# Four transformer layers with streamed weights split into high and low parts

A Trainium2 kernel in raw Bass, and a series of changes to it. Each change is traced through the code, then its result is given.

Weights stream through four-slot rings: SP loads `w_raw`, ACT casts it into `w_hi`, Pool subtracts to get `w_lo`, and PE multiplies each unit with `three`. The semaphores `w_loaded`, `w_hi_ready`, `w_lo_ready` and `unit_done` pass each slot around that ring; `w_loaded` counts 16 for each load of its slot, the others count units. Activations follow the same split: ACT writes `mvh`, DVE writes `mvl`, and `mv_hi` and `mv_lo` count those writes, apart from the `p_in` tiles, which `p_hi` and `p_lo` count. ACT also writes squares into the four-slot `sq`, PE sums them into bank `STAT`, and DVE turns the sums into a scale that PE spreads into bank `BCAST`. Projections use the four `LIN` banks under `bank_free`, while `a_out`, `b_mix_out` and the products of `down` use all eight banks in the order of `BACK`.

## The inputs

The reference program's inputs, by name, type and shape:

~~~text
x: float32 [1, 512, 1024]
p: float32 [2, 1, 512, 256]
g_pre_mix: float32 [2, 1024]
w_in: float32 [2, 1024, 2304]
lam_q1: float32 [2, 32]
lam_k1: float32 [2, 32]
lam_q2: float32 [2, 32]
lam_k2: float32 [2, 32]
g_diff_sub: float32 [2, 64]
gmlp_ln_g: float32 [2, 256]
gmlp_ln_b: float32 [2, 256]
w_spatial: float32 [2, 4, 128, 128]
b_spatial: float32 [2, 4, 128]
swa_sinks: float32 [2, 6]
w_out: float32 [2, 1024, 1024]
g_post_mix: float32 [2, 1024]
g_pre_ffn: float32 [2, 1024]
w_ffn_in: float32 [2, 1024, 5632]
w_ffn_out: float32 [2, 2816, 1024]
g_post_ffn: float32 [2, 1024]
w_ple_up: float32 [2, 256, 1024]
w_ple_gate: float32 [2, 1024, 1024]
g_ple_gate: float32 [2, 1024]
g_ple_post: float32 [2, 1024]
ffn_pre_norm_2: float32 [2, 1024]
ffn_pre_w_gate_2: float32 [2, 1024, 2816]
ffn_pre_w_up_2: float32 [2, 1024, 2816]
ffn_pre_w_down_2: float32 [2, 2816, 1024]
mix_norm_2: float32 [2, 1024]
ab_w_in_2: float32 [1, 1024, 3584]
ab_w_out_2: float32 [1, 1024, 1024]
gla_w_in_2: float32 [1, 1024, 3088]
gla_w_a2_2: float32 [1, 16, 512]
gla_b_a_2: float32 [1, 512]
gla_w_out_2: float32 [1, 1024, 1024]
ffn_post_norm_2: float32 [2, 1024]
ffn_post_w_gate_2: float32 [2, 1024, 2816]
ffn_post_w_up_2: float32 [2, 1024, 2816]
ffn_post_w_down_2: float32 [2, 2816, 1024]
final_norm_2: float32 [1024]
~~~

## The kernel

This version passes the check below. Parts that the changes do not touch are left out, as marked.

~~~python
import math
from contextlib import ExitStack
import numpy as np
import concourse.bass as bass
from concourse import mybir
F32 = mybir.dt.float32
F32R = mybir.dt.float32r
I32 = mybir.dt.int32
ACT = mybir.ActivationFunctionType
ALU = mybir.AluOpType
AX = mybir.AxisListType
P = 128
D = 1024
S = 512
KT = D // P
TB = S // P
EPS = 1e-6
NEG = -1e30
FT = 2816 // P
LAYERS = 2
RING = 4
UNIT = 8 * P
DIFF_H, SWA_H, DIL_H, RET_H, GLA_H = 6, 6, 8, 4, 4
GLA_CHUNK = 64
GLA_DV = 256
AQ, AK, AV, BU, BV, CQ, CK, CV = 0, 3, 6, 9, 11, 13, 16, 17
RQ, RK, RV, RG, DQ, DK, DV = 0, 4, 8, 12, 16, 20, 24
GQ, GK, GV, GR, GA = 0, 4, 8, 16, 24
STAT, BCAST = 0, 1
LIN = (2, 3, 4, 5)
BACK = (2, 0, 1, 6, 7, 3, 4, 5)
def slopes():
    k = np.arange(1, 13, dtype=np.float32)
    s = np.exp2(-8.0 * k / 12)
    return s[6:], s[:6]
def linears():
    out = []
    for l in range(LAYERS):
        out += [(f"a_in{l}", 18, 18, 8), (f"a_out{l}", 8, 0, 10), (f"a_ffn_in{l}", 2 * FT, 2 * FT, 8),
                (f"a_ffn_out{l}", FT, 0, FT), (f"a_ple_up{l}", 2, 8, 0), (f"a_gate{l}", 8, 8, 8)]
    for l in range(LAYERS):
        n, cat = ((28, 8), (25, 4))[l]
        out += [(f"b_pre_in{l}", 2 * FT, 2 * FT, 8), (f"b_pre_out{l}", FT, 0, FT),
                (f"b_mix_in{l}", n, n, 8), (f"b_mix_out{l}", 8, 0, cat),
                (f"b_post_in{l}", 2 * FT, 2 * FT, 8), (f"b_post_out{l}", FT, 0, FT)]
    return out
class Linear:
    def __init__(self, n, u0, e0, m0, moving):
        self.n, self.u0, self.e0, self.m0, self.moving = n, u0, e0, m0, moving
def plan():
    u, e, m, out = 0, len(LIN), 0, {}
    for name, n, banks, moving in linears():
        out[name] = Linear(n, u, e, m, moving)
        u, e, m = u + n, e + banks, m + moving
    return out, u
def column_layout():
    at, n = {}, 0
    for name in ("a_pre", "a_post", "a_pre_ffn", "a_post_ffn", "a_gate", "a_ple", "b_pre", "b_mix", "b_post"):
        for l in range(LAYERS):
            at[f"{name}{l}"] = n
            n += 8
# ... lines 62 to 71 left out
def program(nc, x_in, p_in, weights, cols_in, gmlp_in, dist_in, ident_in, rot_in, rotary_in,
# ... lines 73 to 75 left out
    with ExitStack() as ctx:
        def sb(name, shape, dt=F32):
            return ctx.enter_context(nc.sbuf_tensor(name, shape, dt))
        def sem(name):
            return ctx.enter_context(nc.semaphore(name))
# ... lines 81 to 111 left out
        banks = [ctx.enter_context(nc.psum_tensor(f"bank{i}", [P, 512], F32)) for i in range(8)]
# ... lines 113 to 146 left out
        def ge(eng, s, v):
            if not isinstance(v, int) or v > 0:
                eng.wait_ge(s, v)
        def unit_loop(eng, n, body, tail=0):
            head = (n - tail) % RING
            for i in range(head):
                body(0, i)
            turns = (n - tail - head) // RING
            if turns:
                with eng.Fori(0, turns) as t:
                    for j in range(RING):
                        body(t, head + j)
            for i in range(n - tail, n):
                body(0, i)
        class Chain:
            def __init__(self, eng, s):
                self.eng, self.s, self.n = eng, s, 0
            def __call__(self, ins):
                ins.then_inc(self.s, 1)
                self.n += 1
                self.eng.wait_ge(self.s, self.n)
        def col(name, k=0, n=1):
            return cols[:, col_at[name] + k:col_at[name] + k + n]
# ... lines 170 to 172 left out
        def tok(tile, tb, c0, n):
            return big[:, tile, tb * P + c0:tb * P + c0 + n]
        def state(n, h):
            return y[:, 2 * (n % 2) + h // 2, (h % 2) * GLA_DV:(h % 2 + 1) * GLA_DV]
# ... lines 177 to 226 left out
            def __init__(self, pairs, heads, comps, tile0, item0, pair0, block0):
                self.pairs, self.heads, self.comps, self.tile0 = pairs, heads, comps, tile0
                self.item0, self.pair0, self.block0 = item0, pair0, block0
                self.tiles = heads // 2
            def stat(self, t, c):
                q = self.pairs[t]
                return 2 * (t % 4) + c if self.comps == 2 else 8 * (q.qb % 2) + q.h
            def steps(self):
                return len(self.pairs) + 7
            def due(self, t, lag):
                q = t - lag
                if q >= 0 and (q + 1) % self.heads == 0 and q < len(self.pairs):
                    return q // self.heads
                return None
# ... lines 241 to 255 left out
        DIFF_ATT, SWA_ATT, DIL_ATT = (atts[0], atts[2]), (atts[1], atts[3]), atts[4]
        GLA_BLOCK0 = b0
        VT = {"a0": ([AV, AV + 1, AV + 2, BV, BV + 1, CV], 0), "a1": ([AV, AV + 1, AV + 2, BV, BV + 1, CV], 6),
              "b0": ([RV + i for i in range(4)] + [DV + i for i in range(4)], 12),
              "b1": ([GV + i for i in range(8)], 20)}
        NORM = {}
# ... lines 262 to 268 left out
        XR = {}
# ... lines 270 to 272 left out
        XIN = {"a_in1": "a_ple0", "b_pre_in0": "a_ple1", "b_pre_in1": "b_post0"}
# ... lines 274 to 276 left out
        XIN = {k: XR[v] for k, v in XIN.items()}
        FFN = {n: FT * i for i, n in enumerate(("a_ffn_in0", "a_ffn_in1", "b_pre_in0", "b_post_in0", "b_pre_in1",
# ... lines 279 to 281 left out
        def _(sp):
            def load(u, slot):
                return sp.dma_start(w_raw[:, slot, :], weights[bass.ds(u, 1), :, :].rearrange("u p n -> p (u n)"))
# ... lines 285 to 287 left out
            with sp.Fori(0, turns) as t:
                for j in range(RING):
                    sp.wait_ge(w_lo_ready, t * RING + j + 1)
                    load(t * RING + RING + j, j).then_inc(w_loaded[j], 16)
            for u in range(RING + turns * RING, UNITS):
                sp.wait_ge(w_lo_ready, u - RING + 1)
                load(u, u % RING).then_inc(w_loaded[u % RING], 16)
            sp.wait_ge(y_ready, 8)
# ... lines 296 to 298 left out
        def _(pool):
            def split(u, slot):
                pool.wait_ge(w_hi_ready, u + 1)
                nc.gpsimd.tensor_tensor(w_lo[:, slot, :], w_raw[:, slot, :], w_hi[:, slot, :].bitcast(F32),
                                        ALU.subtract).then_inc(w_lo_ready, 1)
            done = [0]
            def splits(until):
                u0 = done[0]
                turns = (until - u0) // RING
                if turns:
                    with pool.Fori(0, turns) as t:
                        for j in range(RING):
                            split(t * RING + u0 + j, (u0 + j) % RING)
                for u in range(u0 + turns * RING, until):
                    split(u, u % RING)
                done[0] = until
            def mask(dst, src, factor):
                nc.gpsimd.tensor_scalar(dst, src, factor, None, ALU.mult).then_inc(keys_masked, 1)
            for l in range(LAYERS):
                a, out = lin[f"a_in{l}"], lin[f"a_out{l}"]
                for i in range(DIFF_H // 2):
                    splits(a.u0 + 8 + 3 * i)
                    pool.wait_ge(bank_free, a.e0 + AK + i + 1)
                    pool.wait_ge(sq_used, 8 * (NORM[f"a_in{l}"] + 1))
                    for c in range(4):
                        mask(diff_keys[4 * i + c], big[:, AK + i, :], col("diff_rows", 4 * i + c))
                splits(out.u0 + 4)
                pool.wait_ge(bank_free, a.e0 + CK + 1)
                pool.wait_ge(scores_done, DIFF_ATT[l].item0 + 48)
                for h in range(SWA_H):
                    mask(swa_keys[h], big[:, CK, :], col("swa_rows", h))
            splits(lin["b_mix_out0"].u0 + 4)
            pool.wait_ge(ret_scores, TB * RET_H)
            pool.wait_ge(rotated, 16)
            for h in range(DIL_H):
                mask(big[:, RQ + h, :], big[:, DK + h // 2, :], col("dil_rows", h % 2))
            splits(UNITS)
        @block.scalar
        def _(act):
            chain = Chain(act, act_chain)
            def weight_hi(slot, loads):
                act.wait_ge(w_loaded[slot], loads)
                nc.scalar.activation(w_hi[:, slot, :], w_raw[:, slot, :], ACT.Copy).then_inc(w_hi_ready, 1)
            def after_unit(L, t, s):
                act.wait_ge(unit_done, t * RING + L.u0 + s + 1)
                loads = (L.u0 + s + RING) // RING + 1
                weight_hi((L.u0 + s) % RING, t * 16 + 16 * loads)
            def plain_units(L):
                unit_loop(act, L.n, lambda t, s: after_unit(L, t, s))
            def square(norm, k, src):
                ge(act, sq_used, 8 * norm + k - 3)
                nc.scalar.activation(sq[:, k % 4, :], src, ACT.Square).then_inc(sq_ready, 1)
            def moving_from_x(name, gain):
                L = lin[name]
                gate = name.startswith("a_gate")
                ge(act, unit_done, L.u0 - 2 if gate else L.u0)
                for k in range(KT):
                    if gate and k == 4:
                        act.wait_ge(unit_done, L.u0)
                    if name in XIN:
                        act.wait_ge(x_ready, XIN[name] + k + 1)
                    else:
                        act.wait_ge(x_loaded, 16)
                    nc.scalar.activation(mvh[:, k, :], x[:, k, :], ACT.Copy, scale=col(gain, k)).then_inc(mv_hi, 1)
                    square(NORM[name], k, x[:, k, :])
            def ffn_in(name):
                L, f0 = lin[name], FFN[name]
                def body(t, s):
                    after_unit(L, t, s)
                    if s % 2 == 0:
                        act.wait_ge(bank_free, t * RING + L.e0 + s + 1)
                        ring = (s // 2) % 2
                        nc.scalar.activation(s1[:, ring, :], g1[:, ring, :], ACT.Silu).then_inc(silu_done, 1)
                unit_loop(act, L.n, body)
            def ffn_out(name, in_name, tail=0):
                L, f0 = lin[name], FFN[in_name]
                def cast(t, s):
                    act.wait_ge(hidden_ready, t * RING + f0 + s + 1)
                    src = big[:, bass.ds(t * RING + s, 1), :].rearrange("p a b -> p (a b)")
                    nc.scalar.activation(mvh[:, s % 4, :], src, ACT.Copy).then_inc(mv_hi, 1)
                act.wait_ge(unit_done, L.u0)
                for f in range(4):
                    cast(0, f)
                if name[0] == "a":
                    l = int(name[-1])
                    act.wait_ge(p_loaded, 16 * (l + 1))
                    nc.scalar.activation(mvh[:, 4:6, :], y[:, 0:2, :], ACT.Copy).then_inc(p_hi, 1)
                def body(t, s):
                    after_unit(L, t, s)
                    cast(t, s + 4)
# ... lines 389 to 391 left out
            def emit(block_n, b, bank, tile0, tiles, scale):
                act.wait_ge(ot_done, block_n + 1)
                src = bank[:, 0:tiles * P].rearrange("p (a b) -> p a b", b=P)
                dst = mvh[:, tile0:tile0 + tiles, b * P:(b + 1) * P]
                if scale is None:
                    nc.scalar.activation(dst, src, ACT.Copy).then_inc(mv_hi, 1)
                else:
                    nc.scalar.activation(dst, src, ACT.Copy, scale=scale).then_inc(mv_hi, 1)
# ... lines 400 to 435 left out
            def transposed_values(key):
                tiles, n0 = VT[key]
                for i, m in enumerate(tiles):
                    act.wait_ge(vt_done, n0 + i + 1)
                    nc.scalar.activation(big[:, m, :], banks[6 + i % 2][:, :], ACT.Copy).then_inc(vt_copied, 1)
            def emit_gated(n, tile0, tiles, b):
                act.wait_ge(gated_ready, n + 1)
                src = (scr[:, 8:10, :] if tiles == 8 else gtmp[:, b % 2:b % 2 + 1, :]).rearrange(
                    "p a (b c) -> p (a b) c", c=P)
                nc.scalar.activation(mvh[:, tile0:tile0 + tiles, b * P:(b + 1) * P], src,
                                     ACT.Copy).then_inc(mv_hi, 1)
            def gla():
                act.wait_ge(bank_free, lin["b_mix_in1"].e0 + 25)
                for m in range(8):
                    chain(nc.scalar.activation(big[:, GR + m, :], big[:, GR + m, :], ACT.Silu))
# ... lines 451 to 472 left out
            for u in range(RING):
                weight_hi(u, 16)
            act.wait_ge(consts, 48)
            for l in range(LAYERS):
                moving_from_x(f"a_in{l}", f"a_pre{l}")
                act.dma_start(tab[:, 1280:2560], dist_in).then_inc(tables, 16)
                act.dma_start(tab[:, 0:1280], gmlp_in[l]).then_inc(tables, 16)
                plain_units(lin[f"a_in{l}"])
                transposed_values(f"a{l}")
                act.wait_ge(lam_sum, l + 1)
                nc.scalar.activation(lam_s[:, 2:4], lam_s[:, 0:2], ACT.Exp).then_inc(lam_exp, 1)
                attention(DIFF_ATT[l])
                for g in range(2):
                    act.wait_ge(gated_ready, 2 * l + g + 1)
                    nc.scalar.activation(mvh[:, 3 + g, :], gtmp[:, g, :], ACT.Copy).then_inc(mv_hi, 1)
                attention(SWA_ATT[l])
                L = lin[f"a_out{l}"]
                for i in range(8):
                    after_unit(L, 0, i)
                    nc.scalar.activation(y[:, i, :], banks[BACK[i]][:, :], ACT.Copy)
                    square(NORM[f"a_out{l}"], i, banks[BACK[i]][:, :])
                moving_from_x(f"a_ffn_in{l}", f"a_pre_ffn{l}")
                act.dma_start(y[:, 0:2, :], p_in[l]).then_inc(p_loaded, 16)
                ffn_in(f"a_ffn_in{l}")
                ffn_out(f"a_ffn_out{l}", f"a_ffn_in{l}")
                act.wait_ge(p_lo, l + 1)
                for n in range(8):
                    nc.scalar.activation(y[:, n, :], banks[BACK[n]][:, :], ACT.Copy)
                    square(NORM[f"a_ffn_out{l}"], n, banks[BACK[n]][:, :])
                moving_from_x(f"a_gate{l}", f"a_gate{l}")
                plain_units(lin[f"a_ple_up{l}"])
                L = lin[f"a_gate{l}"]
                for i in range(8):
                    after_unit(L, 0, i)
                    act.wait_ge(bank_free, L.e0 + i + 1)
                    nc.scalar.activation(s1[:, i % 2, :], g1[:, i % 2, :], ACT.Sigmoid).then_inc(gate_sig, 1)
                    if i:
                        act.wait_ge(z_ready, 8 * l + i)
                        square(NORM[f"a_ple{l}"], i - 1, y[:, i - 1, :])
                act.wait_ge(z_ready, 8 * l + 8)
                square(NORM[f"a_ple{l}"], 7, y[:, 7, :])
            for l in range(LAYERS):
                moving_from_x(f"b_pre_in{l}", f"b_pre{l}")
                if l == 0:
                    act.dma_start(tab[:, :], ret_dil_in).then_inc(tables, 16)
                    act.dma_start(y[:, 0:4, :], rotary_in).then_inc(tables, 16)
                else:
                    act.dma_start(tab[:, 0:256], gla_in).then_inc(tables, 16)
                    act.dma_start(tab[0:33, 256:768], wa2_in).then_inc(tables, 16)
                ffn_in(f"b_pre_in{l}")
                ffn_out(f"b_pre_out{l}", f"b_pre_in{l}")
                moving_from_x(f"b_mix_in{l}", f"b_mix{l}")
                plain_units(lin[f"b_mix_in{l}"])
                if l == 0:
                    act.wait_ge(bank_free, lin["b_mix_in0"].e0 + 28)
                    for h in range(RET_H):
                        chain(nc.scalar.activation(big[:, RG + h, :], big[:, RG + h, :], ACT.Silu))
                    transposed_values("b0")
                    for b in range(TB):
                        emit_gated(2 * LAYERS + b, 0, 4, b)
                    attention(DIL_ATT)
# ... lines 534 to 543 left out
        def _(dve):
            chain = Chain(dve, dve_chain)
            def rsqrt(out, src, scale, n):
# ... lines 547 to 551 left out
                for _ in range(3):
# ... lines 553 to 555 left out
                    chain(nc.vector.scalar_tensor_tensor(out=out, in0=t, scalar=1.5, in1=out,
                                                         op0=ALU.add, op1=ALU.mult))
            def rstd_diag(norm):
                dve.wait_ge(sq_used, 8 * (norm + 1))
                rsqrt(sm_y[:, 0:TB], banks[STAT][:, 0:TB], 1.0 / D, TB)
                nc.vector.tensor_tensor(diag[:, :, :], ident[:, :].unsqueeze(1).broadcast_to([P, TB, P]),
                                        sm_y[:, 0:TB].unsqueeze(2).broadcast_to([P, TB, P]),
                                        ALU.mult).then_inc(diag_ready, 1)
            def rstd_spread(norm):
                dve.wait_ge(bcast_done, norm + 1)
                chain(nc.vector.tensor_copy(rstd_b[:, :], banks[BCAST][:, :]))
            def rstd(norm):
                rstd_diag(norm)
                rstd_spread(norm)
            def enter(name, gain, update=None):
                L = lin[name]
                for k in range(KT + 1):
                    if update is not None and k < KT:
                        update(k)
                    if k:
                        dve.wait_ge(mv_hi, L.m0 + k)
                        nc.vector.scalar_tensor_tensor(out=mvl[:, k - 1, :], in0=x[:, k - 1, :],
                                                       scalar=col(gain, k - 1), in1=mvh[:, k - 1, :].bitcast(F32),
                                                       op0=ALU.mult, op1=ALU.subtract).then_inc(mv_lo, 1)
            def post(gain):
                def update(k):
# ... lines 582 to 595 left out
            def add_down(L):
                def update(k):
                    if k == 0:
                        dve.wait_ge(unit_done, L.u0 + FT)
                    nc.vector.scalar_tensor_tensor(out=x[:, k, :], in0=banks[BACK[k]][:, :], scalar=0.5,
                                                   in1=x[:, k, :], op0=ALU.mult, op1=ALU.add).then_inc(x_ready, 1)
                return update
            def add_mix(L):
                def update(k):
                    dve.wait_ge(unit_done, L.u0 + k + 1)
                    nc.vector.tensor_tensor(x[:, k, :], banks[BACK[k]][:, :], x[:, k, :],
                                            ALU.add).then_inc(x_ready, 1)
                return update
            def project(name):
                L = lin[name]
                def body(t, s):
                    dve.wait_ge(unit_done, t * RING + L.u0 + s + 1)
                    dst = big[:, bass.ds(t * RING + s, 1), :].rearrange("p a b -> p (a b)")
                    nc.vector.tensor_tensor(dst, banks[LIN[s % 4]][:, :], rstd_b[:, :], ALU.mult).then_inc(bank_free, 1)
                unit_loop(dve, L.n, body)
            def ffn_in(name):
                L, f0 = lin[name], FFN[name]
                def body(t, s):
                    ring = (s // 2) % 2
                    dve.wait_ge(unit_done, t * RING + L.u0 + s + 1)
                    dst = (g1 if s % 2 == 0 else u1)[:, ring, :]
                    nc.vector.tensor_tensor(dst, banks[LIN[s % 4]][:, :], rstd_b[:, :], ALU.mult).then_inc(bank_free, 1)
                    if s % 2:
                        dve.wait_ge(silu_done, t * 2 + f0 + s // 2 + 1)
                        dve.wait_ge(bank_free, t * RING + L.e0 + s + 1)
                        dst = big[:, bass.ds(t * 2 + s // 2, 1), :].rearrange("p a b -> p (a b)")
                        nc.vector.tensor_tensor(dst, s1[:, ring, :], u1[:, ring, :], ALU.mult).then_inc(hidden_ready, 1)
                unit_loop(dve, L.n, body)
            def ffn_out(name):
                L = lin[name]
                def body(t, s):
                    dve.wait_ge(mv_hi, t * RING + L.m0 + s + 1)
                    src = big[:, bass.ds(t * RING + s, 1), :].rearrange("p a b -> p (a b)")
                    nc.vector.tensor_tensor(mvl[:, s % 4, :], src, mvh[:, s % 4, :].bitcast(F32),
                                            ALU.subtract).then_inc(mv_lo, 1)
                for f in range(4):
                    body(0, f)
# ... lines 638 to 646 left out
            def emit(m0, block_n, b, bank, tile0, tiles, scale):
                dve.wait_ge(mv_hi, m0 + 1)
                src = bank[:, 0:tiles * P].rearrange("p (a b) -> p a b", b=P)
                at = (slice(None), slice(tile0, tile0 + tiles), slice(b * P, (b + 1) * P))
                if scale is None:
                    nc.vector.tensor_tensor(mvl[at], src, mvh[at].bitcast(F32), ALU.subtract).then_inc(mv_lo, 1)
                else:
                    nc.vector.scalar_tensor_tensor(out=mvl[at], in0=src, scalar=scale, in1=mvh[at].bitcast(F32),
                                                   op0=ALU.mult, op1=ALU.subtract).then_inc(mv_lo, 1)
            def attention(a, m0):
                n, H = len(a.pairs), a.heads
# ... lines 658 to 711 left out
            def lam(l):
                init = 0.8 - 0.6 * math.exp(-0.3 * l)
                v = col(f"lam{l}", 0, 128).rearrange("p (a b c) -> p a b c", b=2, c=32)
                prod = onorm[:, 0, 0:64].rearrange("p (a c) -> p a c", c=32)
                chain(nc.vector.tensor_tensor(prod, v[:, :, 0, :], v[:, :, 1, :], ALU.mult))
                nc.vector.reduce_sum(lam_s[:, 0:2], prod, AX.X).then_inc(lam_sum, 1)
                dve.wait_ge(lam_exp, l + 1)
                chain(nc.vector.tensor_tensor(lam_s[:, 5:6], lam_s[:, 3:4], lam_s[:, 2:3], ALU.subtract))
                chain(nc.vector.tensor_scalar(lam_s[:, 4:5], lam_s[:, 5:6], -init, None, ALU.add))
                chain(nc.vector.tensor_scalar(neg_sinks, col(f"sinks{l}", 0, SWA_H), -1.0, None, ALU.mult))
                chain(nc.vector.tensor_scalar(col(f"g_sub{l}"), col(f"g_sub{l}"), 1.0 - init, None, ALU.mult))
            def gmlp(l, m0):
# ... lines 724 to 750 left out
                for g in range(2):
                    dve.wait_ge(mv_hi, m0 + g + 1)
                    nc.vector.tensor_tensor(mvl[:, 3 + g, :], gtmp[:, g, :], mvh[:, 3 + g, :].bitcast(F32),
                                            ALU.subtract).then_inc(mv_lo, 1)
            def head_norm(src, dst, heads, width):
                for h in range(heads):
                    chain(nc.vector.bn_stats(stats6[:, 6 * h:6 * h + 6], src(h)))
                for h in range(heads):
                    chain(nc.vector.bn_aggr(mean_var[:, 2 * h:2 * h + 2], stats6[:, 6 * h:6 * h + 6]))
                rsqrt(sm_y[:, 0:heads], mean_var[:, 1:2 * heads:2], 1.0, heads)
                for h in range(heads):
                    last = nc.vector.tensor_scalar(dst(h), src(h), mean_var[:, 2 * h:2 * h + 1], sm_y[:, h:h + 1],
                                                   ALU.subtract, ALU.mult)
                last.then_inc(onorm_ready, 1)
            def rotary():
                tiles = [(RQ + i, 0) for i in range(8)] + [(DQ + i, 1) for i in range(8)]
                for i, (m, kind) in enumerate(tiles):
                    dve.wait_ge(rot_done, i + 1)
                    chain(nc.vector.tensor_tensor(scr[:, i % 2, :], banks[i % 4][:, :], y[:, 2 * kind + 1, :], ALU.mult))
                    chain(nc.vector.tensor_tensor(big[:, m, :], big[:, m, :], y[:, 2 * kind, :], ALU.mult))
                    nc.vector.tensor_tensor(big[:, m, :], big[:, m, :], scr[:, i % 2, :], ALU.add).then_inc(rotated, 1)
            def retention(m0):
# ... lines 773 to 782 left out
                for b in range(TB + 1):
# ... lines 784 to 789 left out
                    if b:
                        gated(b - 1, m0, [banks[4 + b - 1]], RG, gtmp[:, (b - 1) % 2:(b - 1) % 2 + 1, :], RET_BLOCK0,
                              2 * LAYERS)
            def gated(b, m0, src, gate, dst, block0, g0):
                n = 4 * len(src)
                dve.wait_ge(ot_done, block0 + b + 1)
# ... lines 796 to 804 left out
                nc.vector.tensor_tensor(mvl[at], dst.rearrange("p a (b c) -> p (a b) c", c=P),
                                        mvh[at].bitcast(F32), ALU.subtract).then_inc(mv_lo, 1)
            def gla(m0):
                nc.vector.memset(big[32:33, GA, :], 1.0).then_inc(alow_ready, 1)
# ... lines 809 to 831 left out
                for b in range(TB):
# ... lines 833 to 852 left out
                    if b:
                        gated(b - 1, m0, [banks[4 + 2 * ((b - 1) % 2)], banks[5 + 2 * ((b - 1) % 2)]], GR,
                              scr[:, 8:10, :], GLA_BLOCK0, 2 * LAYERS + TB)
                dve.wait_ge(mv_lo, m0 + TB - 1)
                gated(TB - 1, m0, [banks[6], banks[7]], GR, scr[:, 8:10, :], GLA_BLOCK0, 2 * LAYERS + TB)
            nc.vector.memset(ones[:, :], 1.0).then_inc(ones_set, 1)
            nc.vector.memset(small[:, :], 0.0).then_inc(bank_free, len(LIN))
            dve.wait_ge(consts, 48)
            dve.wait_ge(x_loaded, 16)
            update = None
            n_tables = 0
            for l in range(LAYERS):
# ... lines 865 to 881 left out
                for n in range(4):
                    if n == 0:
                        dve.wait_ge(unit_done, up.u0 + 1)
                    nc.vector.tensor_copy(big[:, n, :], banks[LIN[n]][:, :]).then_inc(bank_free, 1)
                rstd_spread(NORM[f"a_ffn_out{l}"])
                add = post(f"a_post_ffn{l}")
                def update(k):
                    add(k)
                    if k == 1:
                        dve.wait_ge(unit_done, up.u0 + 2)
                        for n in range(4):
                            nc.vector.tensor_copy(big[:, 4 + n, :], banks[LIN[n]][:, :]).then_inc(bank_free, 1)
                enter(f"a_gate{l}", f"a_gate{l}", update)
                rstd(NORM[f"a_gate{l}"])
                L = lin[f"a_gate{l}"]
                for i in range(9):
                    if i < 8:
                        dve.wait_ge(unit_done, L.u0 + i + 1)
                        nc.vector.tensor_tensor(g1[:, i % 2, :], banks[LIN[i % 4]][:, :], rstd_b[:, :],
                                                ALU.mult).then_inc(bank_free, 1)
                    if i:
                        dve.wait_ge(gate_sig, 8 * l + i)
# ... lines 904 to 907 left out
            for l in range(LAYERS):
# ... lines 909 to 915 left out
                m0 = lin[f"b_mix_out{l}"].m0
                dve.wait_ge(tables, 16 * (6 + 2 * l))
                if l == 0:
                    dve.wait_ge(bank_free, lin["b_mix_in0"].e0 + 28)
                    rotary()
                    retention(m0)
                    dve.wait_ge(vt_copied, 20)
                    attention(DIL_ATT, m0 + TB)
                else:
                    dve.wait_ge(bank_free, lin["b_mix_in1"].e0 + 25)
                    gla(m0)
                L = lin[f"b_mix_out{l}"]
                enter(f"b_post_in{l}", f"b_post{l}", add_mix(L))
                rstd(NORM[f"b_post_in{l}"])
                ffn_in(f"b_post_in{l}")
                ffn_out(f"b_post_out{l}")
                update = add_down(lin[f"b_post_out{l}"])
            for k in range(KT):
                update(k)
            rstd(NORM["final"])
            for k in range(KT):
                nc.vector.scalar_tensor_tensor(out=y[:, k, :], in0=x[:, k, :], scalar=col("final", k),
                                               in1=rstd_b[:, :], op0=ALU.mult, op1=ALU.mult).then_inc(y_ready, 1)
        @block.tensor
        def _(pe):
            def three(bank, slot, tile, k, first, last):
                hi, lo = w_hi[:, slot, tile * P:(tile + 1) * P], w_lo[:, slot, tile * P:(tile + 1) * P]
                nc.tensor.matmul(bank[:, :], hi, mvh[:, k, :], start=first, stop=False)
                nc.tensor.matmul(bank[:, :], hi, mvl[:, k, :], start=False, stop=False)
                return nc.tensor.matmul(bank[:, :], lo, mvh[:, k, :], start=False, stop=last)
            def wide(name, norm=None):
                L = lin[name]
                back = [f"a_out{l}" for l in range(LAYERS)] + [f"b_mix_out{l}" for l in range(LAYERS)]
                def body(t, s, first=False):
                    slot = (L.u0 + s) % RING
                    pe.wait_ge(w_lo_ready, t * RING + L.u0 + s + 1)
                    bank = banks[BACK[s] if name in back else LIN[s % 4]]
                    if name not in back:
                        pe.wait_ge(bank_free, t * RING + L.e0 + s - 3)
                    for k in range(8):
                        if first:
                            pe.wait_ge(mv_lo, L.m0 + k + 1)
                        last = three(bank, slot, k, k, k == 0, k == 7)
                        if first and k < 7:
                            sum_squares(norm, k)
                    last.then_inc(unit_done, 1)
                return L, body
            def sum_squares(norm, k):
                pe.wait_ge(sq_ready, 8 * norm + k + 1)
                for b in range(TB):
                    last = nc.tensor.matmul(banks[STAT][:, b:b + 1], sq[:, k % 4, b * P:(b + 1) * P],
                                            ones[:, 0:1], start=(k == 0 and b == 0), stop=(k == 7),
                                            skip_group_check=True)
                last.then_inc(sq_used, 1)
            def stats(norm):
                pe.wait_ge(sq_ready, 8 * norm + 2)
                for k in range(KT):
                    sum_squares(norm, k)
            def spread(norm):
                pe.wait_ge(diag_ready, norm + 1)
                nc.tensor.matmul(banks[BCAST][:, :], ones[:, :], diag[:, :, :].rearrange("p a b -> p (a b)"),
                                 start=True, stop=True).then_inc(bcast_done, 1)
            def from_x(name, norm):
                L, body = wide(name, norm)
                body(0, 0, True)
                sum_squares(norm, KT - 1)
                spread(norm)
                body(0, 1)
                rest(L, body, 2)
            def rest(L, body, done):
                head = (L.n - done) % RING
                for i in range(done, done + head):
                    body(0, i)
                turns = (L.n - done - head) // RING
                if turns:
                    with pe.Fori(0, turns) as t:
                        for j in range(RING):
                            body(t, done + head + j)
            def from_cat(name):
                L, body = wide(name)
                pe.wait_ge(mv_lo, L.m0 + L.moving)
                return L, body
            def down(name):
                L = lin[name]
                def body(t, s, first=False):
                    slot = (L.u0 + s) % RING
                    pe.wait_ge(w_lo_ready, t * RING + L.u0 + s + 1)
                    pe.wait_ge(mv_lo, t * RING + L.m0 + s + 1)
                    for n in range(8):
                        if first and BACK[n] in LIN:
                            pe.wait_ge(bank_free, L.e0 - 3 + LIN.index(BACK[n]))
                        last = three(banks[BACK[n]], slot, n, s % 4, first, s == FT - 1)
                    last.then_inc(unit_done, 1)
                body(0, 0, True)
                body(0, 1)
                with pe.Fori(0, (FT - 6) // RING) as t:
                    for j in range(RING):
                        body(t, 2 + j)
                for f in range(FT - 4, FT):
                    body(0, f)
            def ple_unit(l, n0):
                L = lin[f"a_ple_up{l}"]
                i = n0 // 4
                pe.wait_ge(w_lo_ready, L.u0 + i + 1)
                pe.wait_ge(p_lo, l + 1)
                for n in range(4):
                    pe.wait_ge(bank_free, L.e0 + n0 + n - 3)
                    for k in range(2):
                        last = three(banks[LIN[n]], (L.u0 + i) % RING, 2 * n + k, 4 + k, k == 0, k == 1)
                last.then_inc(unit_done, 1)
            def transpose_values(key):
                tiles, n0 = VT[key]
                for i, m in enumerate(tiles):
                    ge(pe, vt_copied, n0 + i - 1)
                    for b in range(TB):
                        last = nc.tensor.transpose(banks[6 + i % 2][:, b * P:(b + 1) * P],
                                                   big[:, m, b * P:(b + 1) * P], ident[:, :])
                    last.then_inc(vt_done, 1)
            def attention(a):
                n, H = len(a.pairs), a.heads
                def scores(t):
                    q = a.pairs[t]
                    ge(pe, scores_scaled, a.item0 + a.comps * (t - 1))
                    if q.qb == 0:
                        pe.wait_ge(keys_masked, a.keys0 + q.masked)
                    for c, (lhs, rhs) in enumerate(q.parts):
                        nc.tensor.matmul(banks[2 * (t % 2) + c][:, 0:q.nkb * P], lhs, rhs, start=True,
                                         stop=True).then_inc(scores_done, 1)
                scores(0)
                for t in range(a.steps()):
# ... lines 1046 to 1061 left out
                    if 2 <= t <= n + 1:
# ... lines 1063 to 1065 left out
                        if q.h == 0 and q.qb >= 2:
                            pe.wait_ge(mv_lo, a.m0 + q.qb - 1)
                        for kb in range(q.nkb):
                            last = nc.tensor.matmul(banks[6 + q.qb % 2][:, q.h * 64:(q.h + 1) * 64],
# ... lines 1070 to 1075 left out
            def transpose_out(block_n, dst, tiles, src):
                pe.wait_ge(onorm_ready, block_n + 1)
                for m in range(tiles):
                    last = nc.tensor.transpose(dst[m // 4][:, (m % 4) * P:(m % 4 + 1) * P],
                                               src[:, m // 4, (m % 4) * P:(m % 4 + 1) * P], ident[:, :])
                last.then_inc(ot_done, 1)
            def gmlp(l):
                pe.wait_ge(vn_ready, l + 1)
                for g in range(4):
                    p0 = 64 * (g % 2)
                    for b in range(TB):
                        last = nc.tensor.matmul(banks[g // 2][p0:p0 + 64, b * P:(b + 1) * P],
                                                tok(BV + g // 2, b, p0, 64), tab[:, 512 + g * P:512 + (g + 1) * P],
                                                start=True, stop=True)
                    if g % 2:
                        last.then_inc(mixed_done, 1)
            def rotary():
                tiles = [(RQ + i, 0) for i in range(8)] + [(DQ + i, 1) for i in range(8)]
                for i, (m, kind) in enumerate(tiles):
                    ge(pe, rotated, i - 3)
                    nc.tensor.matmul(banks[i % 4][:, :], rot[:, kind, :], big[:, m, :], start=True,
                                     stop=True).then_inc(rot_done, 1)
            def retention():
                pe.wait_ge(rotated, 16)
                for h in range(RET_H + 1):
                    if h < RET_H:
                        for jt in range(TB):
                            i = TB * h + jt
                            ge(pe, ret_decayed, i - 3)
                            nc.tensor.matmul(banks[i % 4][:, 0:S - jt * P], big[:, RK + h, jt * P:(jt + 1) * P],
                                             big[:, RQ + h, jt * P:S], start=True, stop=True).then_inc(ret_scores, 1)
                    if h:
                        r = h - 1
# ... lines 1109 to 1117 left out
            def gla():
                pe.wait_ge(alow_ready, 1)
                for b in range(TB):
                    nc.tensor.matmul(banks[b][:, :], big[0:33, GA, b * P:(b + 1) * P], tab[0:33, 256:768],
                                     start=True, stop=True).then_inc(z_done, 1)
                pe.wait_ge(log_a, TB)
                for h in range(GLA_H):
# ... lines 1125 to 1144 left out
                for b in range(TB + 1):
                    if b < TB:
                        for n in (2 * b, 2 * b + 1):
# ... lines 1148 to 1151 left out
                            for h in range(GLA_H):
                                nc.tensor.matmul(banks[2 * (n % 2) + h // 2][:, (h % 2) * GLA_DV:(h % 2 + 1) * GLA_DV],
                                                 y[p0:p0 + 64, 4 + h, b * P:(b + 1) * P],
                                                 big[p0:p0 + 64, GV + 2 * h:GV + 2 * h + 2, b * P:(b + 1) * P],
                                                 start=True, stop=True).then_inc(kv_done, 1)
                        if b >= 2:
                            pe.wait_ge(gated_ready, 2 * LAYERS + TB + b - 1)
# ... lines 1159 to 1179 left out
            for l in range(LAYERS):
                from_x(f"a_in{l}", NORM[f"a_in{l}"])
                pe.wait_ge(bank_free, lin[f"a_in{l}"].e0 + 18)
                transpose_values(f"a{l}")
                pe.wait_ge(vt_copied, 6 * (l + 1))
# ... lines 1185 to 1203 left out
            for l in range(LAYERS):
                from_x(f"b_pre_in{l}", NORM[f"b_pre_in{l}"])
                down(f"b_pre_out{l}")
                from_x(f"b_mix_in{l}", NORM[f"b_mix_in{l}"])
                pe.wait_ge(bank_free, lin[f"b_mix_in{l}"].e0 + lin[f"b_mix_in{l}"].n)
                pe.wait_ge(tables, 16 * (6 + 2 * l))
                if l == 0:
# ... lines 1211 to 1227 left out
def tiles_of(w):
    k, n = w.shape
    return w.reshape(k // P, P, n // P, P).transpose(2, 1, 0, 3).reshape(n // P, P, k)
def weight_units(i):
    out = []
    def ffn(gate, up, down):
        g, u = tiles_of(gate), tiles_of(up)
        out.append(np.stack([g, u], axis=1).reshape(-1, P, UNIT))
        out.append(down.reshape(FT, P, D))
# ... lines 1237 to 1258 left out
def column_table(i):
    at, n = column_layout()
    t = np.zeros((P, n), np.float32)
    for l in range(LAYERS):
# ... lines 1263 to 1266 left out
        t[:, at[f"g_sub{l}"]] = np.tile(i["g_diff_sub"][l], 2)
# ... lines 1268 to 1281 left out
def gmlp_table(i):
    out = []
    for l in range(LAYERS):
        w = i["w_spatial"][l].transpose(2, 0, 1).reshape(P, 4 * P)
        bias = np.repeat(i["b_spatial"][l].reshape(2, 2, 1, P), 64, axis=2).reshape(2, P, P)
        out.append(np.concatenate([np.tile(i["gmlp_ln_g"][l], (P, 1)), np.tile(i["gmlp_ln_b"][l], (P, 1)), w,
                                   bias.transpose(1, 0, 2).reshape(P, 2 * P)], axis=1))
    return np.ascontiguousarray(np.stack(out))
# ... lines 1290 to 1321 left out
def kernel(**inputs):
# ... lines 1323 to 1336 left out
    args = [nc.dram_tensor(f"in_{k}", a.shape, mybir.dt.from_np(a.dtype), kind="ExternalInput").ap()
            for k, a in arrays.items()]
    out = nc.dram_tensor("out_y", (P, KT, S), F32, kind="ExternalOutput").ap()
# ... lines 1340 to 1344 left out
~~~

## The check

Each version is built for the chip and then run in the instruction-level simulator with its race detector on. The run must end, and the outputs must be finite and agree with the reference within bounds. A version can fail by a data race (a PSUM bank conflict among them), a semaphore race, a deadlock, NaN or inf, wrong values, a read of memory that it has not written, or a refusal by the build. The simulator fills memory that was never written with NaN and refuses most reads of bytes that still belong to an earlier tile.

## Change 1, to the kernel above

~~~diff
--- before.py
+++ after.py
@@ -353,8 +353,8 @@
                 gate = name.startswith("a_gate")
                 ge(act, unit_done, L.u0 - 2 if gate else L.u0)
                 for k in range(KT):
-                    if gate and k == 4:
-                        act.wait_ge(unit_done, L.u0)
+                    if gate and k in (1, 4):
+                        after_unit(lin[f"a_ple_up{name[-1]}"], 0, k // 4)
                     if name in XIN:
                         act.wait_ge(x_ready, XIN[name] + k + 1)
                     else:
@@ -500,7 +500,6 @@
                     nc.scalar.activation(y[:, n, :], banks[BACK[n]][:, :], ACT.Copy)
                     square(NORM[f"a_ffn_out{l}"], n, banks[BACK[n]][:, :])
                 moving_from_x(f"a_gate{l}", f"a_gate{l}")
-                plain_units(lin[f"a_ple_up{l}"])
                 L = lin[f"a_gate{l}"]
                 for i in range(8):
                     after_unit(L, 0, i)
~~~

The change makes the scalar engine refill the weight slots of the two a_ple_up units inside moving_from_x, at k = 1 and k = 4, and drops the later plain_units call. Two things are to be checked: whether the unit_done wait at k = 1 can be met before the gate's later mv_hi increments, and whether each a_ple_up unit gets exactly one weight_hi, with its own slot and load count.

`linears()` puts 18, 8, 44 and 22 units first, so `a_ple_up0` is units 92 and 93 and `a_gate0` starts at 94. At k = 1, `k // 4` is 0 and ACT waits for `unit_done` 93. DVE places `dve.wait_ge(unit_done, up.u0 + 1)` ahead of `enter`, and its `update(1)` waits for `up.u0 + 2` ahead of the first `dve.wait_ge(mv_hi, L.m0 + k)`. Both units therefore finish before any gate `mv_hi` is consumed, and the wait at k = 1 is met. The wait at k = 4 is for 94, the same count as the removed line, so `mvh` tiles 4 and 5 stay guarded.

For unit 92, `after_unit` gives slot 0 and (92 + 4) // 4 + 1 = 25 loads, which is unit 96. For unit 93 it gives slot 1 and 25 loads, which is unit 97. SP issues those loads at `w_lo_ready` 93 and 94, counts that units 92 and 93 needed themselves. The dropped `plain_units` ran exactly these two bodies, since `head` is 2 % 4 = 2. `w_hi_ready` still reaches 97 and 98 ahead of the gate's own refills, one per unit.

Verdict: it passes the check.

Result: the version passed the check.

## Change 2, on top of change 1

~~~diff
--- before.py
+++ after.py
@@ -500,6 +500,7 @@
                     nc.scalar.activation(y[:, n, :], banks[BACK[n]][:, :], ACT.Copy)
                     square(NORM[f"a_ffn_out{l}"], n, banks[BACK[n]][:, :])
                 moving_from_x(f"a_gate{l}", f"a_gate{l}")
+                plain_units(lin[f"a_ple_up{l}"])
                 L = lin[f"a_gate{l}"]
                 for i in range(8):
                     after_unit(L, 0, i)
~~~

The change adds a plain_units call for a_ple_up after moving_from_x for the gate, which itself calls after_unit for those two units. Two things are to be checked: whether weight_hi writes a w_hi slot only when no matmul or split still needs its contents, and whether each w_hi_ready count that split waits for stands for the unit that split then reads.

`a_ple_up0` is units 92 and 93. In the version it starts from, `moving_from_x` already calls `after_unit` for them, filling `w_hi` slots 0 and 1 with units 96 and 97. The added `plain_units` has `head` = 2 and repeats both calls. Its `unit_done` waits, 93 and 94, are long met, so `w_hi` slot 0 is rewritten with nothing ordering it against the split and matmuls of unit 96.

`w_hi_ready` gets 97 and 98 from the first pair and would get 99 and 100 from the second. The split of unit 98 waits for 99, which would then stand for a second cast of unit 96, not for slot 2.

Those increments come only when the repeated casts end; the first of them fails earlier, at its source. The first cast of unit 96 lets Pool split it, which raises `w_lo_ready` to 97. SP needs just that count to issue load 100 into `w_raw` slot 0, that slot's 26th load. The repeated cast reads slot 0 after waiting for 25 loads, so the DMA write and the ACT read are unordered.

Verdict: it fails with a data race.

Result: the version failed with a data race.

~~~text
RaceCondition: Single-core race (core 0)
READ(w_raw) without proper synchronization with prior op WRITE(w_raw) that updates w_loaded0 to 416, but this READ only waited on w_loaded0 >= 400. The prior op is SDMA packets on HWDGE queue of SP (qSPDynamicHW) engines 0,1,2,3,4,5,6,7,8,9,10,11,12,13,14,15 (#100 on engine 0).
Prior Instruction I-72 :  SP DMACopy out=[dt.float32@w_raw_set:[[4096, 128], [1, 1024]], R64[SP_bcreg0_lo:SP_bcreg0_hi]] in=[dt.float32@in_weights_set:R[SP_tmp_70][[1024, 128], [1, 1024]], R64[SP_bcreg0_lo:SP_bcreg0_hi]] queue=qSPDynamicHW mode=Copy oob_is_err=True cce_op=AluOpType.bypass single_packet=False ant_dge_precooked=True  update:S[w_loaded0]+=16
[cut]
~~~

## Change 3, to the kernel above

~~~diff
--- before.py
+++ after.py
@@ -28,7 +28,7 @@
 GQ, GK, GV, GR, GA = 0, 4, 8, 16, 24
 STAT, BCAST = 0, 1
 LIN = (2, 3, 4, 5)
-BACK = (2, 0, 1, 6, 7, 3, 4, 5)
+BACK = (2, 0, 3, 4, 5, 1, 6, 7)
 def slopes():
     k = np.arange(1, 13, dtype=np.float32)
     s = np.exp2(-8.0 * k / 12)
@@ -943,21 +943,17 @@
                 nc.tensor.matmul(bank[:, :], hi, mvh[:, k, :], start=first, stop=False)
                 nc.tensor.matmul(bank[:, :], hi, mvl[:, k, :], start=False, stop=False)
                 return nc.tensor.matmul(bank[:, :], lo, mvh[:, k, :], start=False, stop=last)
-            def wide(name, norm=None):
+            def wide(name):
                 L = lin[name]
                 back = [f"a_out{l}" for l in range(LAYERS)] + [f"b_mix_out{l}" for l in range(LAYERS)]
-                def body(t, s, first=False):
+                def body(t, s):
                     slot = (L.u0 + s) % RING
                     pe.wait_ge(w_lo_ready, t * RING + L.u0 + s + 1)
                     bank = banks[BACK[s] if name in back else LIN[s % 4]]
                     if name not in back:
                         pe.wait_ge(bank_free, t * RING + L.e0 + s - 3)
                     for k in range(8):
-                        if first:
-                            pe.wait_ge(mv_lo, L.m0 + k + 1)
                         last = three(bank, slot, k, k, k == 0, k == 7)
-                        if first and k < 7:
-                            sum_squares(norm, k)
                     last.then_inc(unit_done, 1)
                 return L, body
             def sum_squares(norm, k):
@@ -976,12 +972,31 @@
                 nc.tensor.matmul(banks[BCAST][:, :], ones[:, :], diag[:, :, :].rearrange("p a b -> p (a b)"),
                                  start=True, stop=True).then_inc(bcast_done, 1)
             def from_x(name, norm):
-                L, body = wide(name, norm)
-                body(0, 0, True)
-                sum_squares(norm, KT - 1)
-                spread(norm)
-                body(0, 1)
-                rest(L, body, 2)
+                L, body = wide(name)
+                def product(j, k):
+                    last = three(banks[LIN[j]], (L.u0 + j) % RING, k, k, k == 0, k == KT - 1)
+                    if k == KT - 1:
+                        last.then_inc(unit_done, 1)
+                for k in range(KT - 3):
+                    pe.wait_ge(mv_lo, L.m0 + k + 1)
+                    for j in range(min(k, RING)):
+                        product(j, k)
+                    if k < RING:
+                        pe.wait_ge(w_lo_ready, L.u0 + k + 1)
+                        pe.wait_ge(bank_free, L.e0 + k - 3)
+                        for i in range(k + 1):
+                            product(k, i)
+                    sum_squares(norm, k)
+                for j in range(RING):
+                    for k in range(KT - 3, KT):
+                        if j == 0:
+                            pe.wait_ge(mv_lo, L.m0 + k + 1)
+                        product(j, k)
+                        if j == 0:
+                            sum_squares(norm, k)
+                    if j == 2:
+                        spread(norm)
+                rest(L, body, RING)
             def rest(L, body, done):
                 head = (L.n - done) % RING
                 for i in range(done, done + head):
~~~

The change reorders BACK and rewrites from_x so that the first four units accumulate together, k by k, in the four LIN banks. Two things are to be checked: whether every BACK bank has been read before product, sum_squares or spread writes it, and whether w_lo_ready for all four units can arrive without ACT first needing an sq_used count that from_x issues after that wait.

In `enter`, the `mv_lo` increment for tile k follows `update(k + 1)` on DVE, whose queue the Trainium skill's PSUM page calls strict FIFO. After the wait for `L.m0 + k + 1`, `BACK[0]` to `BACK[k + 1]` have been read where the update is `add_mix` or `add_down`. That is banks 2 and 0 at k = 0, then 3, 4 and 5 at k = 1, 2 and 3, the order in which `product` and `sum_squares` first write them. Bank 1 is `BACK[5]`, and `spread` follows all eight waits. The banks hold.

For `a_gate0`, `L.u0` is 94. At k = 2 PE waits for `w_lo_ready` 97, the split of unit 96, having issued `sum_squares` for k = 0 and 1 only. Pool's split waits for `w_hi_ready` 97, the refill after unit 92. ACT issues that refill in `plain_units`, behind all of `moving_from_x`. There, `square` at k = 6 waits for `sq_used` of 8 * norm + 3, while PE has given 8 * norm + 2. The missing count is `sum_squares(norm, 2)`, behind PE's own wait. PE, Pool and ACT wait in a circle.

Verdict: it deadlocks.

Result: the version deadlocked.

~~~text
DeadlockException: Deadlock detected!
simulate(): machine quiescent with 21 timeline(s) still parked — deadlock:
  core 0 I-1136: parked on SemWait { wait: SyncWait { sync_type: semaphore, id: 121, ant_name: Some("sq_used"), wait_mode: sem_ge_imm, wait_value: Some(35), wait_reg: None }, receive_overhead_ns: 8 }
  core 0 I-1138: parked on DeviceAcquire { device: Engine { engine: Activation, component: WAIT_STAGE }, role: OTHER, parts: DeviceParts { mask: 65535, mode: 0 } }
  core 0 I-1140: parked on DeviceAcquire { device: Engine { engine: Activation, component: WAIT_STAGE }, role: OTHER, parts: DeviceParts { mask: 65535, mode: 0 } }
  core 0 I-1142: parked on DeviceAcquire { device: Engine { engine: Activation, component: WAIT_STAGE }, role: OTHER, parts: DeviceParts { mask: 65535, mode: 0 } }
[cut]
~~~
